# A change to a kernel

A Trainium2 kernel in raw Bass. Each change is traced through the code before it is run; then its result is given, and at the end why.

## The inputs

From the reference program:

~~~python
D_MODEL = 1024
BATCH = 1
SEQ = 256
DEPTH = 2
N_A_LAYERS = DEPTH // 2
N_B_LAYERS = DEPTH - N_A_LAYERS
LRU_WIDTH = 1280
LRU_BLOCK = 256
LRU_HEADS = LRU_WIDTH // LRU_BLOCK
CONV_WIDTH = 4
LRU_C = 8.0
N_HEADS = 8
N_KV_HEADS = 4
HEAD_DIM = 128
KV_GROUP = N_HEADS // N_KV_HEADS
MOBA_BLOCK = 256
MOBA_TOPK = 3
Q_CHUNK = 16
REL_BUCKETS = 32
REL_MAX_DIST = 128
D_FF = -(-8 * D_MODEL // (3 * 256)) * 256
RMS_EPS = 1e-6
NEG_INF = -1e30
PLE_DIM = 256
D_MIX = D_MODEL
MLA_HEADS = 8
MLA_NOPE = 64
MLA_ROPE = 32
MLA_V = 64
Q_LORA = 256
KV_LORA = 128
DIL_HEADS = 8
DIL_HEAD_DIM = 64
DIL_CONFIGS = ((128, 1), (512, 4), (2048, 16))
D_FF_2 = 2816
MACARON = 0.5
ROPE_THETA = 10000.0
EPS = 1e-6
Q_BLOCK = 128
NEG = -1e30
N_NORMS = 8
MLA_WIDTH = MLA_HEADS * MLA_V
DIL_WIDTH = DIL_HEADS * DIL_HEAD_DIM
N_IN = Q_LORA + KV_LORA + MLA_ROPE + 3 * DIL_WIDTH
_drawn_inputs = setup_inputs
def setup_inputs(seed=0):
    out = dict(first_inputs(seed))
    for name, value in second_inputs(seed + 1).items():
        if name != "x":
            out[name + "_2"] = value
    return out
def setup_inputs(seed=0):
    import zlib
    import numpy as np
    out = dict(_drawn_inputs(seed))
    spreads = {}
    factors = {'norm_mix': 8.0,
     'norm_ffn': 6.23,
     'lru_b_gates': 8.0,
     'kv_mod_b': 3.214,
     'kv_norm': 8.0,
     'rel_bias': 3.537,
     'q_norm_2': 8.0,
     'kv_norm_2': 4.403,
     'group_out_norm_2': 3.312}
    for name, (base, spread) in spreads.items():
        noise = np.random.default_rng([zlib.crc32(name.encode()), seed]).standard_normal(out[name].shape)
        drawn = base * np.exp(spread * noise) if base else spread * noise
        out[name] = __import__('jax').numpy.asarray(drawn.astype(out[name].dtype))
    for name, factor in factors.items():
        out[name] = (out[name] * factor).astype(out[name].dtype)
    return out
~~~

## The kernel

This version passes the check below. Parts that the changes do not touch are left out, as marked.

~~~python
import math
from contextlib import ExitStack
import numpy as np
import concourse.bass as bass
from concourse import mybir
F32 = mybir.dt.float32
F32R = mybir.dt.float32r
I32 = mybir.dt.int32
ALU = mybir.AluOpType
ACT = mybir.ActivationFunctionType
P = 128
S = 256
# ... lines 13 to 15 left out
FJ = DFF // 256
LRU = 1280
LCH = LRU // P
LHEADS = 5
HEADS = 8
# ... lines 21 to 33 left out
B_LOUT = B_GATE + 3
B_FFN0 = B_LOUT + 5
# ... lines 36 to 47 left out
RING = 3
MOD_GROUPS = 7
MOD_RING = 4
MOD_HALF = DINNER // 2
G_MIX0, G_A0, G_B0, G_KV, G_MIX1, G_A1, G_B1 = range(MOD_GROUPS)
N_MIX0 = 0
L_QLAT, L_KVLAT, L_GDIL, L_GMLA = range(4)
NORM_CHUNKS = [CH] + [2, 1, 4, 4] * LAYERS2
A_MIX0, A_FFN0, A_KV, A_MIX1, A_FFN1 = range(5)
# ... lines 57 to 60 left out
U_LRU, U_FFN0, U_MOBA, U_FFN1 = range(4)
# ... lines 62 to 94 left out
def build(nc, stream, mods, x_t, x_d, rows_d, cols_d, onehot, rb_t, masks, pos, p_t, out):
    scratch = nc.dram_tensor("bias_rows", (HEADS, P, 512), F32, kind="Internal").ap()
    with ExitStack() as ctx:
        def sb(name, shape, dt=F32):
            return ctx.enter_context(nc.sbuf_tensor(name, shape, dt))
        def sem(name):
            return ctx.enter_context(nc.semaphore(name))
        bank = [ctx.enter_context(nc.psum_tensor(f"bank{i}", [P, 512], F32)) for i in range(8)]
        raw = sb("raw", [P, RING, DINNER])
        w_hi = sb("w_hi", [P, RING, DINNER], F32R)
        w_lo = sb("w_lo", [P, RING, DINNER], F32R)
        x = sb("x", [P, 2, D])
        x_in = x[:, :, :].rearrange("p t d -> p (t d)").rearrange("p (c s) -> p c s", c=CH)
        a_hi = sb("a_hi", [P, LCH, S], F32R)
        a_lo = sb("a_lo", [P, LCH, S], F32R)
        hid_hi = sb("hid_hi", [P, 2, 2, S], F32R)
        hid_lo = sb("hid_lo", [P, 2, 2, S], F32R)
        sq = sb("sq", [P, CH, S])
# ... lines 113 to 116 left out
        grow = sb("grow", [P, D])
        stat = sb("stat", [P, 48])
        diag = sb("diag", [P, 2, P])
        ones = sb("ones", [P, P])
# ... lines 121 to 125 left out
        lam = sb("lam", [P, 8, LCH])
        shared = sb("shared", [P, 4 * 2048])
        mod_raw = shared[:, 0:4096].rearrange("p (r n) -> p r n", r=2)
        mod_acc = shared[:, 4096:8192].rearrange("p (r n) -> p r n", r=2)
# ... lines 130 to 137 left out
        def area(at, *shape):
            n = int(np.prod(shape))
            v = work[:, at:at + n]
            if len(shape) == 2:
                v = v.rearrange("p (a b) -> p a b", a=shape[0])
            elif len(shape) == 3:
                v = v.rearrange("p (a b c) -> p a b c", a=shape[0], b=shape[1])
            return v
        y_br = area(0, LCH, S)
        xc = area(2560, LCH, S)
        r_g = area(5120, LCH, S)
# ... lines 149 to 154 stand in the diff
        f_one = area(4096, 2, D)
        affine = area(0, CH, S)
        spare = area(0, 4, 512)
        fin_row = area(2048, D)
        ple_g = area(2048, 2, D)
        gate_s = area(0, 2, 512)
        hid = area(1024, 2, 512)
        q_a = area(0, CH, S)
# ... lines 163 to 187 left out
        xp_all = sb("xp", [P, 4 * (S + 3)])
        xp = xp_all[:, :].rearrange("p (b c s) -> p b c s", b=2, c=2)
        rope_r = xp_all[:, 0:4 * S].rearrange("p (k s) -> p k s", k=4)
        eps = sb("eps", [P, 1])
        warm = sb("warm", [P, 1])
        rb_sb = sb("rb_sb", [32, HEADS])
        def col(name, k):
            return cols[:, COL_AT[name] + k:COL_AT[name] + k + 1]
        def modcol(g, k):
# ... lines 197 to 203 stand in the diff
        s_out = sem("out_stored")
        hi_ready, lo_ready, slab_done = sem("hi_ready"), sem("lo_ready"), sem("slab_done")
# ... lines 206 to 212 left out
        grow_landed, gate_row_done, grow_ready = sem("gate_row_landed"), sem("gate_row_made"), sem("gate_row_ready")
        x_landed, fin_landed = sem("x_tokens_landed"), sem("final_row_landed")
        mod_cols = sem("mod_columns_made")
# ... lines 216 to 219 left out
        silu_done, hid_done, hh_ready, hl_ready = sem("silu_done"), sem("hid_done"), sem("hid_hi_ready"), sem("hid_lo_ready")
# ... lines 221 to 223 left out
        row_mm, row_ev = sem("bias_row_made"), sem("bias_row_copied")
        cs_ready = sem("cs_ready")
# ... lines 226 to 244 stand in the diff
        xbr_ready, conv_step, conv_done, y_ready = sem("xbr_copied"), sem("conv_step"), sem("conv_done"), sem("gelu_ready")
# ... lines 246 to 252 stand in the diff
        tr_done, pt_done, pv_done, o_done, oh_done = sem("probs_turned"), sem("probs_t_done"), sem("pv_done"), sem("o_done"), sem("o_hi_done")
        rows_zero, swap_ready = sem("rows_zeroed"), sem("halves_exchanged")
# ... lines 255 to 303 left out
        def _(pool):
            def mod_half(u):
                return mods[u // 2][:, u % 2 * MOD_HALF:(u % 2 + 1) * MOD_HALF]
# ... lines 307 to 315 left out
            nc.gpsimd.memset(ones[:, :], 1.0).then_inc(const_ready, 1)
            for u in range(2 * MOD_RING, 5 * MOD_RING):
                slot, _ = mod_slot(u)
                pool.wait_ge(mod_step, u - 2 * MOD_RING + 1)
                pool.dma_start(mod_slots[slot], mod_half(u)).then_inc(mod_landed[slot], 16)
            def mod_loads(lo, hi):
                with pool.Fori(lo // MOD_RING, hi // MOD_RING) as i:
                    for r in range(MOD_RING):
                        src = mods[bass.ds(i * 2 + r // 2, 1)].rearrange("a p n -> p (a n)")[:, r % 2 * MOD_HALF:(r % 2 + 1) * MOD_HALF]
# ... lines 325 to 362 stand in the diff
            pool.wait_ge(gate_row_done, 4)
            pool.dma_start(mask, masks.rearrange("k p s -> p k s")).then_inc(s_late, 16)
# ... lines 365 to 371 left out
            for l in range(LAYERS2):
# ... lines 373 to 375 left out
                for h in range(4):
                    r = slice(32 * rope_slot(h), 32 * rope_slot(h) + 32)
                    ins = nc.gpsimd.tensor_tensor(out=(k_odd if h % 2 else k_even)[r, h // 2::2, :], in0=kr[r, :].unsqueeze(1).to_broadcast([32, 2, S]),
# ... lines 379 to 381 left out
                for h in range(4):
                    r = slice(32 * rope_slot(h), 32 * rope_slot(h) + 32)
                    ins = nc.gpsimd.tensor_tensor(out=q_mla[r, h::4, :], in0=rt_q[r, 0:2, :], in1=rt_q[r, 2:4, :], op=ALU.add)
# ... lines 385 to 390 left out
        def _(pe):
# ... lines 392 to 430 left out
            def turn_piece(src, ready, p, free=None):
# ... lines 432 to 435 left out
                for c in range(4 * h, 4 * h + 4):
                    mm = pe.transpose(bank[4 + c // 2][:, (c % 2) * S + t * P:(c % 2) * S + (t + 1) * P],
                                      src[:, t, c * P:(c + 1) * P], ident[:, :])
                    if t == 1 and c % 2:
                        mm.then_inc(turned, 1)
# ... lines 441 to 445 left out
            def mean_row(v):
                pe.wait_ge(diag_ready, rows_made(v))
# ... lines 448 to 457 stand in the diff
                at, total = norm_at(n), NORM_CHUNKS[n]
                done = before(NORM_CHUNKS, n)
                for c in range(total):
                    pe.wait_ge(sq_ready, done + c + 1)
                    mm = pe.matmul(bank[stat_bank(n)][:, 0:S], ones[:, :], sq[:, at + c, :], start=(c == 0), stop=(c == total - 1))
                mm.then_inc(stat_ready, 1)
            def keep_warm(n, b=1):
                for _ in range(n):
                    pe.matmul(bank[b][:, 0:P], ones[:, :], ident[:, :], start=True, stop=True)
            def slab_pair(slots, outs, chunk_ready):
                for c in range(CH):
                    pe.wait_ge(nl_ready, chunk_ready + c + 1)
                    for slot, out in zip(slots, outs):
                        for m in range(2):
                            mm = product(out[:, m * S:(m + 1) * S], *weights(slot, c * 256 + m * P, P), a_hi[:, c, :], a_lo[:, c, :],
                                         start=(c == 0 and m == 0), stop=(c == CH - 1))
# ... lines 474 to 487 stand in the diff
                    for k, out in enumerate((bank[par], bank[2 + par])):
                        pe.wait_ge(lo_ready, ready + k)
                        if j is not None:
                            pe.wait_ge(hid_done, j + (f0 - 1))
                        feature_slab(slot + k, out, chunk_ready if k == 0 else None).then_inc(slab_done, 1)
                def down(j, ready, slot, par, first=False, last=False):
                    pe.wait_ge(lo_ready, ready)
                    pe.wait_ge(hl_ready, j + (f0 + 1))
                    sums_slab(slot, hid_hi[:, par], hid_lo[:, par], first, last).then_inc(slab_done, 1)
                pe.wait_ge(lo_ready, b + 2)
# ... lines 498 to 505 stand in the diff
                        group(2 * k + (2 + h), 6 * k + (b + 6 + 3 * h), b + 5 + 3 * h, None, h)
                        down(2 * k + (1 + h), 6 * k + (b + 8 + 3 * h), b + 7 + 3 * h, (1 + h) % 2)
# ... lines 508 to 513 stand in the diff
                def score(k):
                    if k >= 2:
                        pe.wait_ge(sc_done, heads[k] - 1)
                    for t in range(2):
                        out = bank[k % 2][:, 0:P] if t == 0 else bank[k % 2][:, P:384]
                        parts = qk(k, t)
                        for i, (lhs, rhs) in enumerate(parts):
                            mm = pe.matmul(out, lhs, rhs, start=(t == 0 and i == 0), stop=(i == len(parts) - 1), skip_group_check=True)
                    mm.then_inc(qk_done, 1)
                def turn(k):
# ... lines 524 to 527 left out
                    for t in range(3):
                        mm = pe.transpose(bank[2 + k % 2][:, t * P:(t + 1) * P], pr[:, t * P:(t + 1) * P], ident[:, :])
# ... lines 530 to 572 left out
            for hd in range(LHEADS):
# ... lines 574 to 577 left out
                for k in range(2):
# ... lines 579 to 581 left out
                    for c in range(2):
                        for m in range(2):
                            mm = product(bank[b][:, m * S:(m + 1) * S], *weights(s, (hd % 2) * 1024 + c * 512 + k * 256 + m * P, P),
# ... lines 585 to 591 stand in the diff
            keep_warm(12, 3)
            for i in range(LHEADS):
                need_slab(B_LOUT + i)
                pe.wait_ge(zl_ready, i + 1)
                sums_slab(B_LOUT + i, a_hi[:, 2 * i:2 * i + 2], a_lo[:, 2 * i:2 * i + 2], i == 0, i == LHEADS - 1).then_inc(slab_done, 1)
# ... lines 597 to 601 left out
            pe.wait_ge(grow_ready, 2)
            mod_reduce(G_B0, 3, range(8))
            turn_normed(U_LRU)
            def second_row(g):
# ... lines 606 to 612 stand in the diff
            slab_pair((B_KV, B_KV + 1), (bank[0], bank[1]), before(APPLY_CHUNKS, A_KV))
            mod_reduce(G_MIX1, 3)
            for i in range(2, 4):
                need_slab(B_KV + i)
                if i == 3:
                    pe.wait_ge(modc_ready, G_MIX1 + 1)
# ... lines 619 to 767 left out
        def _(act):
            made = [0]
            def split_to(n):
                for s in range(made[0], min(n, SLABS)):
                    act.wait_ge(landed[s % RING], 16 * (s // RING + 1))
                    if s >= RING:
                        act.wait_ge(slab_done, s - RING + 1)
                    act.copy(w_hi[:, s % RING, :], raw[:, s % RING, :]).then_inc(hi_ready, 1)
                made[0] = max(made[0], min(n, SLABS))
# ... lines 777 to 912 left out
            act.activation(lam[:, 0, :], lam_c, ACT.Abs).then_inc(lam_act, 1)
            act.wait_ge(lam_act, 1)
            act.activation(lam[:, 1, :], lam[:, 0, :], ACT.Exp, scale=-1.0).then_inc(lam_act, 1)
# ... lines 916 to 918 left out
            for h in range(HEADS):
                act.wait_ge(row_mm, h + 1)
                act.copy(bias_rows[:, h, :], bank[h % 2][:, :]).then_inc(row_ev, 1)
            rsqrt(N_MIX0, D)
# ... lines 923 to 936 stand in the diff
                act.copy(xp[:, i % 2, :, 3:S + 3], sums[:, :].rearrange("p (c s) -> p c s", c=2))
                for m in range(2):
                    c = 2 * i + m
                    ins = act.activation(xc[:, c, :], sums[:, m * S:(m + 1) * S], ACT.Identity,
                                         scale=col("conv_w", 3 * LCH + c), bias=col("conv_b", c))
# ... lines 942 to 949 left out
            act.wait_ge(slab_done, B_GATE)
            for hd in range(LHEADS):
# ... lines 952 to 958 stand in the diff
                    else:
                        act.wait_ge(gate_done, 2 * hd + k + 1 - sum(h < hd for h in GATE_ENDS))
                    for m in range(2):
                        c = 2 * hd + m
# ... lines 963 to 985 stand in the diff
            ffn(0, B_FFN0)
            split_to(B_KV + 2)
            x_norm(U_FFN0, A_KV, lambda c: scale1[:, 2 * CH + c:2 * CH + c + 1], lambda c: modcol(G_KV, c))
# ... lines 989 to 1001 left out
            def queries(i):
                act.wait_ge(slab_done, B_Q + i + 1)
                act.activation(q_a[:, 2 * i:2 * i + 2, :], bank[i][:, :].rearrange("p (c s) -> p c s", c=2), ACT.Copy,
                               scale=P ** -0.5).then_inc(qkv_act, 1)
# ... lines 1006 to 1052 left out
            for l in range(LAYERS2):
# ... lines 1054 to 1159 left out
                for i in range(4):
# ... lines 1161 to 1163 left out
                    for t in range(2):
                        ins = act.activation(gate_s[:, i % 2, t * S:(t + 1) * S], bank[4 + i][:, t * S:(t + 1) * S], ACT.Sigmoid,
                                             scale=pre_r[:, t:t + 1])
# ... lines 1167 to 1172 left out
        def _(dve):
            made = [0]
# ... lines 1175 to 1216 stand in the diff
                                         in1=cols[:, gain:gain + CH], op0=ALU.add, op1=ALU.mult).then_inc(scale_ready, 1)
            def root(n, features):
# ... lines 1219 to 1221 left out
                dve.scalar_tensor_tensor(out=nwt[:, :], in0=bank[stat_bank(n)][:, 0:S], scalar=EPS * features, in1=nwt[:, :],
                                         op0=ALU.add, op1=ALU.mult).then_inc(newton, 1)
                dve.wait_ge(newton, 2 * n + 2)
                dve.scalar_tensor_tensor(out=rstd[:, n % 2, :], in0=nwt[:, :], scalar=1.5, in1=rs0[:, :], op0=ALU.add, op1=ALU.mult).then_inc(rstd_ready, 1)
# ... lines 1226 to 1304 left out
            def normed(ap, n, src, gain, hi, lo, shift=None, at=0, ahead=1):
                a0, m = before(APPLY_CHUNKS, ap), APPLY_CHUNKS[ap]
                def low(c):
                    dve.wait_ge(nh_ready, a0 + c + 1)
                    if shift is None:
                        ins = dve.tensor_tensor(lo(c), sq[:, at + c, :], hi(c).bitcast(F32), ALU.subtract)
                    else:
                        ins = dve.scalar_tensor_tensor(out=lo(c), in0=sq[:, at + c, :], scalar=shift(c), in1=hi(c).bitcast(F32),
                                                       op0=ALU.add, op1=ALU.subtract)
                    ins.then_inc(nl_ready, 1)
# ... lines 1315 to 1354 left out
            def ffn(i, b):
# ... lines 1356 to 1372 left out
                def hidden(j, par, up, first=False):
                    if i >= 2:
# ... lines 1375 to 1380 left out
                        dve.tensor_tensor(hid[:, par, :], hid[:, par, :], gate_s[:, par, :], ALU.mult).then_inc(hid_done, 1)
# ... lines 1382 to 1384 left out
                    dve.tensor_tensor(hid[:, par, :], bank[2 + par][:, :], gate_s[:, par, :], ALU.mult).then_inc(hid_done, 1)
                def hidden_lo(j, par):
                    dve.wait_ge(hh_ready, j + (f0 + 1))
                    dve.tensor_tensor(hid_lo[:, par].rearrange("p c s -> p (c s)"), hid[:, par, :],
                                      hid_hi[:, par].rearrange("p c s -> p (c s)").bitcast(F32), ALU.subtract).then_inc(hl_ready, 1)
                def low(count, slot):
# ... lines 1391 to 1398 stand in the diff
                angle(0)
                early(0)
# ... lines 1401 to 1418 left out
                with dve.Fori(0, (FJ - 3) // 2) as k:
                    for h in range(2):
# ... lines 1421 to 1427 left out
                        if i == 0:
                            for m, gr in enumerate((G_KV, G_MIX1)):
                                for v in range(2):
                                    u = s0 + 4 * h + 2 * m + v
                                    slot, landings = mod_slot(u)
# ... lines 1433 to 1435 left out
                                    dve.scalar_tensor_tensor(out=acc, in0=mod_slots[slot], scalar=cs[:, bass.ds(2 * k + h, 1)],
                                                             in1=acc, op0=ALU.mult, op1=ALU.add).then_inc(mod_step, 1)
                if i == 0:
                    steps[0] += 32
                made[0] = b + 3 * (FJ - 2) + 5
                j = FJ - 1
# ... lines 1442 to 1444 left out
                if i == 0:
                    mod(G_A1, 6)
# ... lines 1447 to 1452 stand in the diff
            dve.tensor_copy(rbb[0:32, :, :], rb_sb[:, :].unsqueeze(2).to_broadcast([32, HEADS, P])).then_inc(rbb_ready, 1)
            dve.memset(rbb[32:33, :, :], 1.0).then_inc(rbb_ready, 1)
# ... lines 1455 to 1457 left out
            def lam_link(ins):
                lam_n[0] += 1
                ins.then_inc(lam_dve, 1)
                dve.wait_ge(lam_dve, lam_n[0])
# ... lines 1462 to 1464 left out
            lam_link(dve.tensor_tensor(s1, u, s2, ALU.mult))
            lam_link(dve.tensor_tensor(s2, s1, s1, ALU.mult))
            lam_link(dve.tensor_scalar(v, s2, 1.0 / ATANH_LAST, None, ALU.mult))
            for d in range(ATANH_LAST - 2, 1, -2):
                lam_link(dve.scalar_tensor_tensor(out=v, in0=v, scalar=1.0 / d, in1=s2, op0=ALU.add, op1=ALU.mult))
            lam_link(dve.scalar_tensor_tensor(out=v, in0=v, scalar=1.0, in1=s1, op0=ALU.add, op1=ALU.mult))
            at = COL_AT["lambda"]
# ... lines 1472 to 1477 stand in the diff
                mod(G_MIX0, kc)
            root(N_MIX0, D)
            split_to(1)
            mod_columns(G_MIX0, 7)
            scale_of(0, G_MIX0, CH, COL_AT["norm_mix"])
            split_to(2)
# ... lines 1484 to 1489 stand in the diff
                for k in range(3):
                    for m in range(2):
                        c = 2 * i + m
                        if k:
                            dve.wait_ge(conv_step, conv_count(i, k - 1, m))
                        ins = dve.scalar_tensor_tensor(out=xc[:, c, :], in0=xp[:, i % 2, m, k:k + S], scalar=col("conv_w", k * LCH + c),
# ... lines 1496 to 1565 stand in the diff
            mod_columns(G_KV, 1)
            scale_of(2, G_KV, CH, COL_AT["kv_norm"])
            affine_low(A_KV)
            split_to(B_KV + 3)
            mod_columns(G_MIX1, 3)
            scale_of(3, G_MIX1, CH, COL_AT["norm_mix"] + CH)
# ... lines 1572 to 1664 left out
            def rope_dilated(dst, g, sums, scale, taken, swaps):
# ... lines 1666 to 1674 left out
                for m in range(2):
                    r = slice(64 * m, 64 * m + 64)
                    ins = dve.tensor_tensor(dst[r, 4 * g + m:4 * g + 4:2, :], rt[r, 0:2, :], rt[r, 2:4, :], ALU.add)
                ins.then_inc(qkv_dve, 1)
            for l in range(LAYERS2):
# ... lines 1680 to 1775 left out
                for i in range(4):
# ... lines 1777 to 1782 left out
                    for t in range(2):
                        ins = dve.tensor_tensor(ple_g[:, t, cut], f_tok[:, t, cut], grow[:, cut], ALU.mult)
# ... lines 1785 to 1801 left out
def affine_at(ap):
    return CH * (ap - A_FFN0)
# ... lines 1804 to 1818 stand in the diff
NORM_STEP = 10
OUT_ORDER = (2, 3, 0, 1)
# ... lines 1821 to 1824 left out
def stream_slabs(a):
    win = a["lru_w_in"][0]
    for at in (LRU, 0):
# ... lines 1828 to 1839 left out
    for l in range(LAYERS2):
# ... lines 1841 to 1854 left out
        pairs = q[:, slots, 64:]
# ... lines 1856 to 1858 left out
        yield from (out[i] for i in OUT_ORDER)
# ... lines 1860 to 1867 left out
def ffn_slabs(gate, up, down):
    d = list(tall(down))
    for j in range(FJ):
        yield wide(gate[:, 256 * j:256 * (j + 1)])
        yield wide(up[:, 256 * j:256 * (j + 1)])
        if j:
            yield d[j - 1]
    yield d[FJ - 1]
# ... lines 1876 to 1883 stand in the diff
    inv_m = (10000.0 ** (-np.arange(0, 32, 2, dtype=np.float32) / np.float32(32))).astype(np.float32)
    inv_d = (10000.0 ** (-np.arange(0, 64, 2, dtype=np.float32) / np.float32(64))).astype(np.float32)
    parts = {
# ... lines 1887 to 1891 left out
        "inv_mla": np.tile(inv_m, 8)[:, None], "inv_dil": np.tile(inv_d, 4)[:, None],
        "sign_mla": np.tile(np.repeat(np.array([-1.0, 1.0], np.float32), 16), 4)[:, None],
        "sign_dil": np.tile(np.repeat(np.array([-1.0, 1.0], np.float32), 32), 2)[:, None],
# ... lines 1895 to 1897 left out
    return np.ascontiguousarray(np.concatenate([parts[n] for n, _ in COLS], axis=1))
# ... lines 1899 to 1954 left out
~~~

## The check

Each version is built for the chip and then run in the instruction-level simulator with its race detector on. The run must end, and the outputs must be finite and agree with the reference within bounds. A version can fail by a data race, a semaphore race, a deadlock, NaN or inf, wrong values, a read of memory that it has not written, or a refusal by the build. The simulator fills memory that was never written with NaN and refuses most reads of bytes that still belong to an earlier tile. The race detector takes semaphore waits and drains, with what follows from them, as order. Queue order serves between TensorE's matmuls and transposes, except in the row-tile case below; on another engine it does not order a compute instruction's write after an earlier compute instruction's read, whatever the distance. It also counts as data races, when nothing orders them, two engines on one PSUM bank and 32-partition quadrant, reads included; two matmuls from different row tiles of one tiling mode into one bank and quadrant; and two Pool instructions in which different Q7 cores both read or both write the same 16 partitions, the cores being counted from each operand's start partition. A wait on an engine's compute instruction covers its earlier compute instructions. Most reads of SBUF or PSUM bytes last written under another tensor's name are refused, padding included.

## Change 1, to the kernel above

~~~diff
--- before.py
+++ after.py
@@ -149,6 +149,7 @@
         i_g = area(7680, LCH, S)
         mod_more = area(0, 2, 2048)
         mod_third = area(6400, 2048)
+        mod_fourth = area(8448, 2048)
         rbb = area(5120, HEADS, P)
         bias_rows = area(6144, HEADS, 512)
         onehot_sb = area(10240, 512)
@@ -197,7 +198,7 @@
             return modc[:, 16 * g + k:16 * g + k + 1]
         s_cols, s_x, s_rb, s_oh = sem("cols_landed"), sem("x_landed"), sem("rb_landed"), sem("onehot_landed")
         landed = [sem(f"slab_landed{r}") for r in range(RING)]
-        mod_landed = [sem(f"mod_landed{r}") for r in range(2 * MOD_RING + len(MOD_AHEAD))]
+        mod_landed = [sem(f"mod_landed{r}") for r in range(2 * MOD_RING)]
         s_late = sem("late_landed")
         s_rows = sem("bias_rows_stored")
         s_bias = sem("bias_landed")
@@ -226,19 +227,11 @@
         mod_step, modc_ready = sem("mod_step"), sem("modc_ready")
         acc_zero = sem("acc_zero")
         mod_slots = [v[:, r, h * MOD_HALF:(h + 1) * MOD_HALF] for v in (mod_raw, mod_more) for r in range(2) for h in range(2)]
-        mod_slots += [sq[:, 4:8, :].rearrange("p c s -> p (c s)"), xp_all[:, 0:MOD_HALF]]
         def mod_slot(u):
             n = MOD_RING
-            if u in MOD_AHEAD:
-                return 2 * n + MOD_AHEAD.index(u), 1
-            return (u % (2 * n), u // (2 * n) + 1) if u < 4 * n else (u % n, u // n - 1 - sum(v < u and v % n == u % n for v in MOD_AHEAD))
-        def slot_user(u):
-            v = u - MOD_RING
-            while v in MOD_AHEAD:
-                v -= MOD_RING
-            return v
+            return (u % (2 * n), u // (2 * n) + 1) if u < 4 * n else (u % n, u // n - 1)
         def mod_sums(g):
-            return mod_third if g == G_A1 else mod_acc[:, g % 2, :]
+            return {G_A1: mod_third, G_MIX1: mod_fourth}[g] if g in (G_A1, G_MIX1) else mod_acc[:, g % 2, :]
         scale_ready = sem("scale_ready")
         lam_act, lam_dve = sem("lambda_act"), sem("lambda_dve")
         pad_zero = sem("pad_zero")
@@ -246,7 +239,7 @@
         xch_ready, xcl_ready = sem("conv_hi_ready"), sem("conv_lo_ready")
         gate_done, gates_ready = sem("gates_made"), sem("gates_ready")
         bi_ready, decay_ready = sem("gated_input_ready"), sem("decay_ready")
-        mult2_step, mult2_ready, mult_ready = sem("mult2_step"), sem("mult2_ready"), sem("mult_ready")
+        mult2_ready, mult_ready, decay_step = sem("mult2_ready"), sem("mult_ready"), sem("decay_step")
         scan_step, z_ready, zh_ready, zl_ready = sem("scan_step"), sem("z_ready"), sem("z_hi_ready"), sem("z_lo_ready")
         qkv_act, qkv_dve, rope_step = sem("qkv_copied_act"), sem("qkv_copied_dve"), sem("rope_step")
         qk_done, sc_done, exp_done, rs_done, pn_done = sem("qk_done"), sem("scores_done"), sem("exp_done"), sem("rsum_done"), sem("probs_done")
@@ -325,38 +318,19 @@
                         used = pool.snap(i * MOD_RING + (r - MOD_RING + 1))
                         pool.wait_ge(mod_step, used)
                         pool.dma_start(mod_slots[r], src).then_inc(mod_landed[r], 16)
-            def mod_load(*halves):
-                for u in halves:
-                    slot, _ = mod_slot(u)
-                    if u not in MOD_AHEAD:
-                        pool.wait_ge(mod_step, slot_user(u) + 1)
-                    pool.dma_start(mod_slots[slot], mod_half(u)).then_inc(mod_landed[slot], 16)
-            def low(s):
-                pool.wait_ge(lo_ready, s)
-                pool.wait_ge(hi_ready, s + 1)
-                nc.gpsimd.tensor_tensor(out=w_lo[:, s % RING, :], in0=raw[:, s % RING, :], in1=w_hi[:, s % RING, :].bitcast(F32),
-                                        op=ALU.subtract).then_inc(lo_ready, 1)
             def row_load(n):
                 if n:
                     pool.wait_ge(f_ready, 4 * n)
                 pool.dma_start(grow[:, :], rows_d[n:n + 1, :].to_broadcast([P, D])).then_inc(grow_landed, 16)
             row_load(0)
-            mod_loads(5 * MOD_RING, 8 * MOD_RING)
-            mod_load(32, 33)
-            pool.wait_ge(conv_done, 5)
-            mod_load(*MOD_AHEAD)
-            low(POOL_LOW[0])
-            mod_load(38, 39)
-            low(POOL_LOW[1])
-            mod_load(36, 37, 40, 41)
-            low(POOL_LOW[2])
-            mod_load(*range(42, 48))
+            mod_loads(5 * MOD_RING, MOD_LAST[G_B0, 0] + MOD_RING)
             row_load(U_FFN0)
-            mod_load(*range(48, 56))
-            for g in (G_KV, G_MIX1):
-                pool.wait_ge(gate_row_done, g - 2)
-                nc.gpsimd.memset(mod_sums(g), 0.0).then_inc(acc_zero, 1)
-            mod_loads(16 * G_KV + 2 * MOD_RING, 16 * G_B1 + MOD_RING)
+            mod_loads(MOD_LAST[G_B0, 0] + MOD_RING, 14 * MOD_RING)
+            pool.wait_ge(gate_row_done, 1)
+            nc.gpsimd.memset(mod_sums(G_KV), 0.0).then_inc(acc_zero, 1)
+            pool.wait_ge(zl_ready, LHEADS)
+            nc.gpsimd.memset(mod_sums(G_MIX1), 0.0).then_inc(acc_zero, 1)
+            mod_loads(14 * MOD_RING, 16 * G_B1 + MOD_RING)
             row_load(U_MOBA)
             mod_loads(16 * G_B1 + MOD_RING, 16 * MOD_GROUPS)
             row_load(U_FFN1)
@@ -448,10 +422,11 @@
                 for t in range(2):
                     mm = pe.matmul(bank[4][:, t * P:(t + 1) * P], ones[:, :], diag[:, t, :], start=True, stop=True)
                 mm.then_inc(row_mm_done, 1)
-            def gate_row(g, half, b):
+            def gate_row(g, half, b, step=1):
+                pe.wait_ge(mod_step, MOD_LAST[g, half])
                 for q in range(2):
                     at = 1024 * half + 512 * q
-                    mm = pe.matmul(bank[b + q][:, :], ones[:, :], mod_sums(g)[:, at:at + 512], start=True, stop=True)
+                    mm = pe.matmul(bank[b + step * q][:, :], ones[:, :], mod_sums(g)[:, at:at + 512], start=True, stop=True)
                 mm.then_inc(gate_row_done, 1)
                 return mm
             def norm_stat(n):
@@ -474,14 +449,14 @@
                         if c == CH - 1:
                             mm.then_inc(slab_done, 1)
             def mod_reduce(g, b, columns=range(16)):
-                pe.wait_ge(mod_step, MOD_LAST[g])
+                pe.wait_ge(mod_step, max(MOD_LAST[g, m // 8] for m in columns))
                 for m in columns:
                     n = min(P, 512 - m * 32)
                     mm = pe.matmul(bank[b][:, m * 32:m * 32 + n], mod_sums(g)[:, m * P:(m + 1) * P], ones[:, 0:n],
                                    start=True, stop=True)
                 mm.then_inc(mod_cols, 1)
                 return mm
-            def ffn(i, b, ap, between):
+            def ffn(i, b, ap, between, at_end=None):
                 f0 = FJ * i
                 def group(j, ready, slot, chunk_ready=None, j_par=None):
                     par = j_par
@@ -498,8 +473,8 @@
                 slab_pair((b, b + 1), (bank[0], bank[2]), before(APPLY_CHUNKS, ap))
                 between()
                 group(None, b + 3, b + 2, None, 1)
-                if i < 2:
-                    pe.wait_ge(grow_ready, 2 * (2 * i + 2))
+                if i == 1:
+                    pe.wait_ge(grow_ready, 8)
                 down(0, b + 5, b + 4, 0, first=True)
                 with pe.Fori(0, (FJ - 3) // 2) as k:
                     for h in range(2):
@@ -508,6 +483,8 @@
                 j = FJ - 1
                 group(j, b + 3 * j, b + 3 * j - 1, None, j % 2)
                 down(j - 1, b + 3 * j + 2, b + 3 * j + 1, (j - 1) % 2)
+                if at_end is not None:
+                    at_end()
                 down(j, b + 3 * j + 3, b + 3 * j + 2, j % 2, last=True)
             def attention(heads, qk, pv, at={}):
                 n = len(heads)
@@ -585,7 +562,6 @@
                                          a_hi[:, 2 * hd + c, :], a_lo[:, 2 * hd + c, :], start=(c == 0 and m == 0), stop=(c == 1))
                     mm.then_inc(slab_done if k == 1 and hd in GATE_ENDS else gate_done, 1)
             pe.wait_ge(gates_ready, 2 * LHEADS)
-            pe.wait_ge(decay_ready, 3)
             keep_warm(16)
             mod_reduce(G_A0, 2, range(8, 16))
             gate_row(G_A0, 0, 0)
@@ -606,7 +582,11 @@
                 def emit():
                     gate_row(g, 1, 4)
                 return emit
-            ffn(0, B_FFN0, A_FFN0, second_row(G_B0))
+            def last_row():
+                pe.wait_ge(hid_done, FJ - 1)
+                gate_row(G_B0, 1, 1, 2)
+            ffn(0, B_FFN0, A_FFN0, lambda: None, last_row)
+            pe.wait_ge(grow_ready, 4)
             mod_reduce(G_KV, 1)
             turn_normed(U_FFN0, b=2)
             need_slab(B_KV + 1)
@@ -923,14 +903,13 @@
             split_to(RING)
             normed_hi(A_MIX0, a_out, lambda c: modcol(G_MIX0, c))
             act.dma_start(x[:, :, :], x_d.rearrange("(t p) d -> p t d", p=P)).then_inc(x_landed, 16)
+            act.wait_ge(row_ev, HEADS)
+            act.dma_start(scratch.rearrange("h p s -> p h s"), bias_rows).then_inc(s_rows, 16)
             for i in range(5):
                 s = B_WIN + i
                 act.wait_ge(slab_done, s + 1)
                 if i == 0:
                     act.wait_ge(pad_zero, 1)
-                if i == 2:
-                    act.wait_ge(row_ev, HEADS)
-                    act.dma_start(scratch.rearrange("h p s -> p h s"), bias_rows).then_inc(s_rows, 16)
                 if i >= 2:
                     act.wait_ge(conv_done, i - 1)
                 sums = bank[i % 4]
@@ -952,7 +931,7 @@
                 act.wait_ge(conv_done, hd + 1)
                 act.copy(a_hi[:, 2 * hd:2 * hd + 2, :], xc[:, 2 * hd:2 * hd + 2, :]).then_inc(xch_ready, 1)
             act.wait_ge(s_rows, 16)
-            for hd in range(LHEADS):
+            def gates(hd):
                 for k, dst in enumerate((r_g, i_g)):
                     if k == 1 and hd in GATE_ENDS:
                         act.wait_ge(slab_done, B_GATE + hd // 2 + 1)
@@ -963,23 +942,48 @@
                         ins = act.activation(dst[:, c, :], bank[(2 * hd + k) % 4][:, m * S:(m + 1) * S], ACT.Sigmoid,
                                              bias=col("b_gates", k * LCH + c))
                     ins.then_inc(gates_ready, 1)
-                if hd in (2, 3):
-                    split_to(B_LOUT + hd - 1)
-            for hd in range(LHEADS):
+            def decay(hd):
                 act.wait_ge(bi_ready, hd + 1)
-                h2 = slice(2 * hd, 2 * hd + 2)
-                act.activation(xc[:, h2, :], r_g[:, h2, :], ACT.Exp, scale=-1.0)
-                act.activation(r_g[:, h2, :], r_g[:, h2, :], ACT.Tanh).then_inc(decay_ready, 1)
-            for hd in range(LHEADS):
+                for c in (2 * hd, 2 * hd + 1):
+                    ins = act.activation(xc[:, c, :], r_g[:, c, :], ACT.Exp, scale=lam[:, 6, c:c + 1])
+                ins.then_inc(decay_step, 1)
+                for c in (2 * hd, 2 * hd + 1):
+                    act.activation(r_g[:, c, :], r_g[:, c, :], ACT.Tanh, scale=lam[:, 7, c:c + 1])
+                act.wait_ge(decay_step, hd + 1)
+                if hd >= 2:
+                    act.wait_ge(mult2_ready, hd - 1)
+                act.activation(sq[:, 2 * (hd % 2):2 * (hd % 2) + 2, :], xc[:, 2 * hd:2 * hd + 2, :], ACT.Square).then_inc(decay_ready, 1)
+            def root_of(hd):
                 act.wait_ge(mult2_ready, hd + 1)
                 v = r_g[:, 2 * hd:2 * hd + 2, :]
                 act.activation(v, v, ACT.Sqrt).then_inc(mult_ready, 1)
-            split_to(B_LOUT + 3)
-            for hd in range(LHEADS):
+            def z_high(hd):
                 act.wait_ge(z_ready, hd + 1)
                 act.copy(a_hi[:, 2 * hd:2 * hd + 2, :], i_g[:, 2 * hd:2 * hd + 2, :]).then_inc(zh_ready, 1)
-                if hd in (2, 3):
-                    split_to(B_LOUT + hd + 2)
+            gates(0)
+            gates(1)
+            split_to(B_LOUT + 1)
+            gates(2)
+            gates(3)
+            split_to(B_LOUT + 2)
+            gates(4)
+            decay(0)
+            decay(1)
+            root_of(0)
+            root_of(1)
+            split_to(B_LOUT + 3)
+            decay(2)
+            z_high(0)
+            decay(3)
+            z_high(1)
+            decay(4)
+            for hd in (2, 3, 4):
+                root_of(hd)
+            z_high(2)
+            split_to(B_LOUT + 4)
+            z_high(3)
+            split_to(B_LOUT + 5)
+            z_high(4)
             split_to(B_FFN0 + 2)
             x_norm(U_LRU, A_FFN0, lambda c: scale1[:, CH + c:CH + c + 1], lambda c: modcol(G_A0, CH + c))
             split_to(B_FFN0 + 3)
@@ -1175,42 +1179,42 @@
             trig = [0]
             def split_to(n):
                 for s in range(made[0], min(n, SLABS)):
-                    if s in POOL_LOW:
-                        continue
-                    if s - 1 in POOL_LOW:
-                        dve.wait_ge(lo_ready, s)
                     dve.wait_ge(hi_ready, s + 1)
                     dve.tensor_tensor(w_lo[:, s % RING, :], raw[:, s % RING, :], w_hi[:, s % RING, :].bitcast(F32),
                                       ALU.subtract).then_inc(lo_ready, 1)
                 made[0] = max(made[0], min(n, SLABS))
             steps = [0]
-            def mod(g, kc):
-                if kc == 0 and g in SUMS_BEFORE:
-                    kind, n = SUMS_BEFORE[g]
-                    dve.wait_ge(gate_row_done if kind else mod_cols, n)
-                for h in range(2):
+            def mod_half(n=1):
+                for _ in range(n):
                     u = steps[0]
+                    g, kc, h = MOD_ORDER[u]
+                    if kc == 0 and g in SUMS_BEFORE:
+                        kind, done = SUMS_BEFORE[g]
+                        dve.wait_ge(gate_row_done if kind else mod_cols, done)
                     slot, landings = mod_slot(u)
                     dve.wait_ge(mod_landed[slot], 16 * landings)
                     acc = mod_sums(g)[:, h * MOD_HALF:(h + 1) * MOD_HALF]
                     if kc == 0:
                         ins = dve.tensor_scalar(acc, mod_slots[slot], cs[:, 0:1], None, ALU.mult)
                     else:
-                        dve.wait_ge(mod_step, u - 1)
+                        dve.wait_ge(mod_step, mod_before(u))
                         ins = dve.scalar_tensor_tensor(out=acc, in0=mod_slots[slot], scalar=cs[:, kc:kc + 1], in1=acc,
                                                        op0=ALU.mult, op1=ALU.add)
                     ins.then_inc(mod_step, 1)
                     steps[0] += 1
+            def mod(g, kc):
+                assert MOD_ORDER[steps[0]] == (g, kc, 0)
+                mod_half(2)
             def mod_columns(g, b, lo=0, hi=16):
                 dve.wait_ge(mod_cols, g + 1)
                 at = COL_AT["mod_b"] + 16 * g
                 dve.tensor_tensor(modc[:, 16 * g + lo:16 * g + hi], bank[b][:, 32 * lo:32 * hi:32], cols[:, at + lo:at + hi],
                                   ALU.add).then_inc(modc_ready, 1)
-            def gate_row_in(u, b):
+            def gate_row_in(u, b, step=1):
                 dve.wait_ge(grow_landed, 16 * (u + 1))
                 dve.wait_ge(gate_row_done, u + 1)
                 for q in range(2):
-                    dve.tensor_tensor(grow[:, 512 * q:512 * q + 512], bank[b + q][:, :], grow[:, 512 * q:512 * q + 512], ALU.add).then_inc(grow_ready, 1)
+                    dve.tensor_tensor(grow[:, 512 * q:512 * q + 512], bank[b + step * q][:, :], grow[:, 512 * q:512 * q + 512], ALU.add).then_inc(grow_ready, 1)
             def scale_of(k, g, at, gain):
                 dve.wait_ge(modc_ready, g + 1)
                 dve.scalar_tensor_tensor(out=scale1[:, CH * k:CH * k + CH], in0=modc[:, 16 * g + at:16 * g + at + CH], scalar=1.0,
@@ -1391,8 +1395,10 @@
                     dve.wait_ge(hi_ready, count)
                     dve.tensor_tensor(w_lo[:, slot, :], raw[:, slot, :], w_hi[:, slot, :].bitcast(F32), ALU.subtract).then_inc(lo_ready, 1)
                 split_to(b + 4)
-                if i < 2:
-                    gate_row_in(2 * i + 1, 4)
+                if i == 0:
+                    mod_half(4)
+                if i == 1:
+                    gate_row_in(U_FFN1, 4)
                 gate(0, 0, b + 1, True)
                 hidden(0, 0, b + 2, True)
                 split_to(b + 5)
@@ -1447,6 +1453,7 @@
                 split_to(b + 3 * j + 4)
                 hidden_lo(j, j % 2)
                 if i == 0:
+                    gate_row_in(U_FFN0, 1, 2)
                     mod(G_A1, 7)
                 split_to(b + 3 * j + 5)
             dve.wait_ge(s_rb, 16)
@@ -1472,6 +1479,7 @@
             lam_link(dve.tensor_scalar(lam[:, 5, :], cols[:, at:at + LCH], -1.0, 0.0, ALU.mult, ALU.max))
             lam_link(dve.scalar_tensor_tensor(out=v, in0=v, scalar=2.0, in1=lam[:, 5, :], op0=ALU.mult, op1=ALU.add))
             lam_link(dve.tensor_scalar(lam[:, 7, :], v, 8.0, None, ALU.mult))
+            lam_link(dve.tensor_scalar(lam[:, 6, :], v, -8.0, None, ALU.mult))
             assert lam_n[0] == LAM_STEPS
             dve.wait_ge(cs_ready, 1)
             for kc in range(8):
@@ -1484,6 +1492,7 @@
             dve.wait_ge(scale_ready, 1)
             normed(A_MIX0, N_MIX0, x_src, lambda c: scale1[:, c:c + 1], a_h, a_l, lambda c: modcol(G_MIX0, c))
             split_to(RING)
+            mod_half(4)
             for i in range(5):
                 s = B_WIN + i
                 dve.wait_ge(xbr_ready, i + 1)
@@ -1496,70 +1505,85 @@
                                                        in1=xc[:, c, :], op0=ALU.mult, op1=ALU.add)
                         ins.then_inc(conv_done if (k, m) == (2, 1) else conv_step, 1)
                 split_to(s + 4)
-                if i % 2:
-                    mod(G_A0, i // 2)
+                mod_half()
             for i in range(5):
                 split_to(B_WIN + 8 + i)
                 if i < 4:
-                    mod(G_A0, 2 + i)
+                    mod_half(2 + (i + 1) % 2)
             for hd in range(LHEADS):
                 dve.wait_ge(xch_ready, hd + 1)
                 dve.tensor_tensor(a_lo[:, 2 * hd:2 * hd + 2, :], xc[:, 2 * hd:2 * hd + 2, :], a_hi[:, 2 * hd:2 * hd + 2, :].bitcast(F32),
                                   ALU.subtract).then_inc(xcl_ready, 1)
             split_to(B_GATE + 3)
-            mod(G_A0, 6)
-            for hd in range(LHEADS):
+            mod_half(2)
+            def gated(hd):
                 h2 = slice(2 * hd, 2 * hd + 2)
                 dve.wait_ge(gates_ready, 2 * hd + 2)
-                for c in (2 * hd, 2 * hd + 1):
-                    dve.tensor_scalar(r_g[:, c, :], r_g[:, c, :], lam[:, 7, c:c + 1], None, ALU.mult)
                 dve.tensor_tensor(i_g[:, h2, :], i_g[:, h2, :], xc[:, h2, :], ALU.mult).then_inc(bi_ready, 1)
-                if hd == 1:
-                    split_to(B_LOUT + 1)
-            for hd in range(LHEADS):
-                h2, tmp = slice(2 * hd, 2 * hd + 2), sq[:, 2 * (hd % 2):2 * (hd % 2) + 2, :]
+            def mult2(hd):
+                h2 = slice(2 * hd, 2 * hd + 2)
                 dve.wait_ge(decay_ready, hd + 1)
-                dve.tensor_tensor(tmp, xc[:, h2, :], xc[:, h2, :], ALU.mult).then_inc(mult2_step, 1)
-                dve.wait_ge(mult2_step, hd + 1)
-                dve.scalar_tensor_tensor(out=r_g[:, h2, :], in0=tmp, scalar=1.0, in1=r_g[:, h2, :], op0=ALU.add, op1=ALU.mult).then_inc(mult2_ready, 1)
-                if hd == 2:
-                    mod(G_A0, 7)
-            def z_low(hd):
-                h2 = slice(2 * hd, 2 * hd + 2)
-                dve.wait_ge(zh_ready, hd + 1)
-                dve.tensor_tensor(a_lo[:, h2, :], i_g[:, h2, :], a_hi[:, h2, :].bitcast(F32), ALU.subtract).then_inc(zl_ready, 1)
-            for hd in range(LHEADS):
+                dve.scalar_tensor_tensor(out=r_g[:, h2, :], in0=sq[:, 2 * (hd % 2):2 * (hd % 2) + 2, :], scalar=1.0, in1=r_g[:, h2, :],
+                                         op0=ALU.add, op1=ALU.mult).then_inc(mult2_ready, 1)
+            def drive(hd):
                 h2 = slice(2 * hd, 2 * hd + 2)
                 dve.wait_ge(mult_ready, hd + 1)
                 dve.tensor_tensor(i_g[:, h2, :], i_g[:, h2, :], r_g[:, h2, :], ALU.mult).then_inc(scan_step, 1)
+            def scan(hd):
+                h2 = slice(2 * hd, 2 * hd + 2)
                 dve.wait_ge(scan_step, 2 * hd + 1)
                 for c in (2 * hd, 2 * hd + 1):
                     ins = dve.tensor_tensor_scan(r_g[:, c, :], xc[:, c, :], i_g[:, c, :], 0.0, ALU.mult, ALU.add)
                 ins.then_inc(scan_step, 1)
                 dve.wait_ge(scan_step, 2 * hd + 2)
                 dve.tensor_tensor(i_g[:, h2, :], r_g[:, h2, :], y_br[:, h2, :], ALU.mult).then_inc(z_ready, 1)
-                if hd == 0:
-                    z_low(0)
-                elif hd > 1:
-                    z_low(hd - 1)
-                if 0 < hd < 4:
-                    mod(G_B0, hd - 1)
-            z_low(LHEADS - 1)
-            mod(G_B0, 3)
+            def z_low(hd):
+                h2 = slice(2 * hd, 2 * hd + 2)
+                dve.wait_ge(zh_ready, hd + 1)
+                dve.tensor_tensor(a_lo[:, h2, :], i_g[:, h2, :], a_hi[:, h2, :].bitcast(F32), ALU.subtract).then_inc(zl_ready, 1)
+            gated(0)
+            gated(1)
+            split_to(B_LOUT + 1)
+            gated(2)
+            gated(3)
+            split_to(B_LOUT + 2)
+            mod_half()
+            gated(4)
+            mod_half()
+            mult2(0)
+            mult2(1)
+            drive(0)
+            scan(0)
+            mod_half()
+            z_low(0)
+            drive(1)
+            scan(1)
+            split_to(B_LOUT + 3)
+            mult2(2)
+            z_low(1)
+            mult2(3)
+            mult2(4)
+            drive(2)
+            scan(2)
+            drive(3)
+            z_low(2)
+            scan(3)
+            split_to(B_LOUT + 4)
+            drive(4)
+            z_low(3)
+            scan(4)
             split_to(B_LOUT + 5)
+            z_low(4)
             mod_columns(G_A0, 2, 8, 16)
             gate_row_in(U_LRU, 0)
-            mod(G_B0, 4)
-            mod(G_B0, 5)
-            split_to(B_FFN0 + 1)
-            mod(G_B0, 6)
-            mod(G_B0, 7)
+            assert steps[0] == MOD_LAST[G_B0, 0], steps
             split_to(B_FFN0 + 2)
             add_gated(U_LRU, B_LOUT + 4)
             mod_columns(G_B0, 3, 0, 8)
             scale_of(1, G_B0, 0, COL_AT["norm_ffn"])
             affine_low(A_FFN0)
             split_to(B_FFN0 + 3)
+            mod_half(4)
             ffn(0, B_FFN0)
             split_to(B_KV + 2)
             add_gated(U_FFN0, B_FFN0 + 3 * FJ - 1)
@@ -1804,15 +1828,19 @@
 def rope_slot(h):
     return (2, 0, 3, 1)[h % 4]
 SUMS_BEFORE = {G_B0: (0, 1), G_KV: (1, 1), G_MIX1: (1, 2), G_B1: (0, 5)}
-MOD_AHEAD = [34, 35]
-POOL_LOW = [B_LOUT + i for i in range(1, 4)]
 GATE_ENDS = (1, 3, 4)
 ATANH_LAST = 17
-LAM_STEPS = 5 + (ATANH_LAST - 3) // 2 + 4
+LAM_STEPS = 5 + (ATANH_LAST - 3) // 2 + 5
 TRIG_AT = [9, 16, 24, 31]
-MOD_ORDER = ([(g, k) for g in (G_MIX0, G_A0, G_B0) for k in range(8)] + [(G_A1, k) for k in range(6)]
-             + [(g, k) for k in range(8) for g in (G_KV, G_MIX1)] + [(G_A1, k) for k in range(6, 8)] + [(G_B1, k) for k in range(8)])
-MOD_LAST = [2 * max(i for i, (h, _) in enumerate(MOD_ORDER) if h == g) + 2 for g in range(MOD_GROUPS)]
+def both(*pairs):
+    return [(g, k, h) for g, k in pairs for h in range(2)]
+MOD_ORDER = (both(*((g, k) for g in (G_MIX0, G_A0) for k in range(8))) + [(G_B0, k, h) for h in range(2) for k in range(8)]
+             + both(*((G_A1, k) for k in range(6))) + both(*((g, k) for k in range(8) for g in (G_KV, G_MIX1)))
+             + both(*((G_A1, k) for k in range(6, 8))) + both(*((G_B1, k) for k in range(8))))
+MOD_LAST = {(g, h): max(i for i, (v, _, w) in enumerate(MOD_ORDER) if (v, w) == (g, h)) + 1 for g in range(MOD_GROUPS) for h in range(2)}
+def mod_before(u):
+    g, k, h = MOD_ORDER[u]
+    return max(i for i in range(u) if MOD_ORDER[i][0] == g and MOD_ORDER[i][2] == h) + 1
 UP2 = 6
 KEY_STEPS, ROPE_STEPS = 10, 14
 WARM_BEFORE, WARM_AFTER = 10, 24
@@ -1876,8 +1904,8 @@
 def mod_slabs(a):
     m, kv = a["mod_w"], a["kv_mod_w"]
     groups = [m[0][:, 0:2048], m[0][:, 2048:4096], m[0][:, 4096:6144], kv, m[1][:, 0:2048], m[1][:, 2048:4096], m[1][:, 4096:6144]]
-    for g, k in MOD_ORDER:
-        yield groups[g][P * k:P * (k + 1)]
+    for u in range(0, len(MOD_ORDER), 2):
+        yield np.concatenate([groups[g][P * k:P * (k + 1), MOD_HALF * h:MOD_HALF * (h + 1)] for g, k, h in MOD_ORDER[u:u + 2]], axis=1)
 def columns(a):
     def cut(v):
         return v.reshape(-1, P).T
~~~

### Trace

1. Hunks in order.
- `mod_fourth = area(8448, 2048)`: work columns 8448 to 10496.
- `mod_landed` shrinks to 8; the `sq` and `xp_all` slots go; `mod_slot` loses its correction; G_MIX1 sums move to `mod_fourth`.
- `mult2_step` becomes `decay_step`.
- Pool: no `low`, no ahead loads; loads 20 to 43, row, 44 to 55, two memsets, the rest.
- `gate_row` gains a `mod_step` wait and a bank step; `mod_reduce` waits per half.
- PE ffn: `grow_ready` wait only for i == 1; `at_end` puts G_B0's row in banks 1 and 3; `decay_ready` wait removed.
- ACT: the bias store moves up; gates, decay, root and z are interleaved.
- DVE: all low splits; half-step modulation; new LRU order; `gate_row_in(U_FFN0, 1, 2)` late.
- Tables: `LAM_STEPS` +1, `MOD_ORDER` of triples, `MOD_LAST` per half, `mod_before`, `mod_slabs`.

2. Modulation count. G_MIX0 takes u 0 to 15. `mod_half(4)` takes 16 to 19, the conv loop 20 to 24, the next loop 3+2+3+2 = 10, so 25 to 34, `mod_half(2)` 35 and 36, and three single halves 37, 38, 39. `steps[0]` is 40. G_B0 half 0 sits at 32 to 39, so `MOD_LAST[G_B0, 0]` is 40 and the assert holds. Then 40 to 43 precede ffn, 44 to 47 are in it, and G_A1's first six rows take 48 to 59. The Fori gives 4 x 8 = 32, so 60 to 91, and `mod(G_A1, 6)` meets index 92.

3. Does each half find its own data? `mods` row u // 2, half u % 2 holds `MOD_ORDER[u]` because `mod_slabs` joins entries u and u + 1, 1024 columns each. Slot 0 lands for u = 0, 8, 16, that is 1, 2, 3, and 16 // 4 - 1 = 3. With no ahead slots, u = 36 in slot 0 asks for 8; the landings are 0, 8, 16, 20, 24, 28, 32, 36, the eighth. The accumulator wait for u = 33 is `mod_before` = 33, its predecessor's increment. These counts close.

4. Pool progress. `mod_loads(20, 44)` waits at most for `mod_step` 40, which DVE reaches before `add_gated(U_LRU`. `row_load(U_FFN0)` waits `f_ready` 4 from that call. Halves 40 to 43 are already issued; 44 to 55 need at most `mod_step` 52. The memsets wait `gate_row_done` 1 and `zl_ready` 5, both earlier. Halves 56 to 59 follow at `mod_step` 53 to 56. No cycle.

5. Sum buffers. B0 uses `mod_acc[0]`, with MIX0's reduce awaited by `mod_cols` 1. KV uses `mod_acc[1]`; its memset waits G_A0's row, which follows G_A0's reduce on PE. B1 reuses `mod_acc[0]` after `mod_cols` 5, and PE issues B0's row before the KV reduce, so that count covers it. `mod_fourth` overlaps `i_g` (7680 to 10240): the last readers are `z_high(4)` and `z_low(4)`, and `zl_ready` 5 closes both, since `z_low` waited on `zh_ready`. It adjoins `mod_third` (6400 to 8448) without overlap. Printed FFN areas end at 6144. Later areas in 163 to 187 are left out.

6. Bias store. ACT waits `row_ev` HEADS before the DMA, and `act.wait_ge(s_rows, 16)` still precedes the first write of `r_g` over `bias_rows`. Conv writes `xc` at 2560 to 5120, clear of 6144. Closed.

7. Decay arithmetic. Before, r was multiplied by `lam[:, 7]`, then Exp(-r) and Tanh(r). Now Exp uses scale `lam[:, 6]` = -8v and Tanh uses 8v, with Square giving exp(-2r); (1 + e^-2r) tanh r is unchanged. The Trainium skill's ScalarE page allows a [128,1] pointer scale, hence the single-column calls. ACT reads `lam` after `bi_ready`, which covers DVE's earlier writes. `lam_n` grows by one and so does `LAM_STEPS`.

8. Decay hazards. Exp writes `xc` after `bi_ready`, which covers DVE's reads. Square reads `xc` after `decay_step` hd + 1. Square on half hd % 2 waits `mult2_ready` hd - 1, which means `mult2(hd-2)` has read it. `decay_ready` sits on Square and covers Tanh. Does Tanh overwrite `r_g` while Exp reads it? No wait stands between them; Tanh itself reads the columns it writes, in the same order. The former `act.activation(r_g[:, h2, :], r_g[:, h2, :], ACT.Tanh)` also directly followed an Exp read, in a version stated to pass. A small doubt stays.

9. Interleave. ACT: decay 0, 1; root 0, 1; decay 2; z0; decay 3; z1; decay 4; roots 2 to 4; z2; z3; z4. DVE `z_low(0)` needs z0, after decay 2, which needs `mult2_ready` 1: met. Decay 4 needs `mult2_ready` 3: `mult2(2)` follows `split_to(B_LOUT + 3)`, whose high part ACT made before decay 2. `mult2(4)` needs `decay_ready` 5, which ACT gives before root 2. `z_low(2)` needs z2, after `scan(2)`. ACT's `split_to(B_LOUT + 4)` needs the first LOUT slab done, needing `zl_ready` 1: met. `split_to(B_LOUT + 5)` needs two slabs, `zl_ready` 2: met. `scan_step` runs 1, 2, ... 10 because each drive is followed by its own scan. No deadlock.

10. PE after the gates. Dropping the `decay_ready` wait leaves `gates_ready` 10, which covers every read of banks 0 to 3 before `keep_warm` and the row writes.

11. The late row. Group 9 used banks 1 and 3, group 10 uses 0 and 2. `pe.wait_ge(hid_done, FJ - 1)` is 10, hidden 0 to 9 done, and hidden 9 used the finished gate. DVE reaches `gate_row_in` after `hidden_lo(10)`; PE's row needs only `down(9)` inputs and `mod_step` 48. `down(10)`'s low part was made before by `split_to(b + 3 * j + 3)`. PE then waits `grow_ready` 4 before `mod_reduce(G_KV, 1)` rewrites bank 1. The first `down` writes banks 4 to 7 after `slab_pair` saw all eight `nl_ready` chunks, so their normalisation readers are done.

12. Does `add_gated` read `grow` after `gate_row_in` completes? Formerly `mod(G_B0, 5)` waited on a later DVE increment, and for FFN0 PE waited `grow_ready` 4 before `down`. Now only `split_to` stands after LRU's row, and for FFN0 `mod(G_A1, 7)` waits `mod_before` = 93, an earlier step. The Trainium skill's VectorE page says queue order does not make a same-engine read-after-write safe. So safety rests on `add_gated`'s own wait, in lines left out (1226 to 1304). `grow_ready` is incremented once per 512-column half while PE waits only on even totals, which fits a per-half wait in that reader but does not prove it.

13. Weighing. Counts, landings, bank reuse and the interleave close. The riskiest new access is `add_gated` on a freshly written `grow`, whose deciding line is not printed; next come `mod_fourth` against later areas and Exp against Tanh. Any of these would be a data race. The riskiest printed access, Pool's memset over `i_g`, is closed by `pool.wait_ge(zl_ready, LHEADS)`. The forecast is a pass, with a data race as the main alternative.

Verdict before the run: it passes the check (chance of passing: 70 in 100).

### Result

The version passed the check. It also gave the right result on a Trainium2 chip.

## Why change 1 passed

A near version failed with a data race:

~~~text
PsumBankConflict: PSUM bank conflict (core 0): PE WRITE(bank1) and the earlier DVE READ(bank1) both use PSUM bank 1, partitions 0-31, and nothing orders them: the earlier instruction is DVE instruction #315 and engine PE is only synchronized with DVE instructions through #314.
Prior Instruction I-11101 : DVE TensorTensor wait:S[gate_row_made]>=2 out=[dt.float32@grow_set:[[1024, 128], [1, 512]]] in=[dt.float32@bank1_set:[[512, 128], [1, 512]], dt.float32@grow_set:[[1024, 128], [1, 512]]] op=AluOpType.add  update:S[gate_row_ready]++1
[cut]
~~~

From that version to this one:

~~~diff
--- before.py
+++ after.py
@@ -587,4 +587,5 @@
                 gate_row(G_B0, 1, 1, 2)
             ffn(0, B_FFN0, A_FFN0, lambda: None, last_row)
+            pe.wait_ge(grow_ready, 4)
             mod_reduce(G_KV, 1)
             turn_normed(U_FFN0, b=2)
~~~

The nearest break is bank 1 after the first FFN. `gate_row(G_B0, 1, 1, 2)` puts the row in banks 1 and 3, and `gate_row_in(U_FFN0, 1, 2)` reads them on DVE. `mod_reduce(G_KV, 1)` then writes bank 1 again.

Nothing else on PE covers that read. `mod_reduce` waits for `mod_step` 90, which DVE reaches inside its Fori, before the row read. The last `down` waits for `hl_ready` 11 and for a low split, both made before `gate_row_in`. So `pe.wait_ge(grow_ready, 4)` is the order: `U_LRU` gives 2, the bank 1 add makes 3, the bank 3 add makes 4.

The near version lacks exactly that line. Its message names the pair: the DVE TensorTensor that waits `gate_row_made` >= 2, reads bank 1 and raises `gate_row_ready`, against a PE write, with PE synchronized only through #314. The PE instruction is not named; likely it is the first matmul of `mod_reduce(G_KV, 1)`.

The rule comes from the check and the message, and the Trainium skill's PSUM page agrees: two engines on one bank and quadrant need an order. Before the change the row went to banks 4 and 5, and `pe.wait_ge(grow_ready, 2 * (2 * i + 2))` stood before `down`.

The trace in hindsight. The forecast was right. Step 11 decided it: it has PE wait for `grow_ready` 4 before `mod_reduce(G_KV, 1)` rewrites bank 1, the very line that the near version lacks.

The recount agrees: 40 halves at the assert, `MOD_LAST` 48 for the second half of G_B0, eight landings in slot 0 by half 36, and `hid_done` 10.

Step 13 ranks `add_gated` above the bank 1 reuse. Step 12 rested on left-out lines, and so did step 4 for `f_ready` and step 5 for later areas. The result settles these, and the Exp and Tanh doubt of step 8, as far as this check goes.

To carry over. When a row moves to a PSUM bank that a later matmul rewrites, check that a wait of TensorE covers the last DVE read of that bank, for instance by counting that read or a later DVE compute instruction; waits on counters which DVE raises before that read do not cover it.
